# A change to a kernel

A Trainium2 kernel in raw Bass for eight cores. Each change is traced through the code before it is run; then its result is given, and at the end why.

## The inputs

From the reference program:

~~~python
D_MODEL = 1024
BATCH = 8
SEQ = 4096
DEPTH = 2
DEC_BATCH = 8
DEC_SEQ = 16
PAST_LEN = 1024
CHUNK = 64
N_EVEN = (DEPTH + 1) // 2
N_ODD = DEPTH // 2
MIX_W = D_MODEL // 2
PROJ_W = 5 * MIX_W
CONV_A_W = 31
CONV_B_W = 3
HEAD_DIM_C = 64
N_HEADS_C = MIX_W // HEAD_DIM_C
BAND_CHUNKS = 8
ATT_WINDOW = BAND_CHUNKS * CHUNK
BAND = ATT_WINDOW + CHUNK
REL_CLIP = 4 * CHUNK
SGU_CHUNK = 128
SGU_GROUPS = 4
SGU_GDIM = MIX_W // SGU_GROUPS
FFN_HIDDEN = ((8 * D_MODEL // 3 + 255) // 256) * 256
NEG_INF = -1e30
kernel_name = 'hybrid_streaming_conv_band_attn_sgu_step'
def setup_inputs(seed: int = 0) -> dict:
    key = jax.random.key(seed)
    ks = jax.random.split(key, 32)
    att_cache = min(ATT_WINDOW, PAST_LEN)
    def nrm(k, shape, scale):
        return jax.random.normal(k, shape, jnp.float32) * scale
    return {
        'x_prompt': nrm(ks[0], (BATCH, SEQ, D_MODEL), 1.0),
        'x_sample': nrm(ks[1], (DEC_BATCH, DEC_SEQ, D_MODEL), 1.0),
        'cache_conv_a': nrm(ks[2], (N_EVEN, DEC_BATCH, CONV_A_W - 1, MIX_W), 0.5),
        'cache_conv_b': nrm(ks[3], (N_EVEN, DEC_BATCH, CONV_B_W - 1, MIX_W), 0.5),
        'cache_k': nrm(ks[4], (N_ODD, DEC_BATCH, att_cache, N_HEADS_C, HEAD_DIM_C), 1.0),
        'cache_v': nrm(ks[5], (N_ODD, DEC_BATCH, att_cache, N_HEADS_C, HEAD_DIM_C), 1.0),
        'norm_mix_even': 1.0 + nrm(ks[6], (N_EVEN, D_MODEL), 0.1),
        'w_in_even': nrm(ks[7], (N_EVEN, D_MODEL, PROJ_W), D_MODEL ** -0.5),
        'conv_a_w': nrm(ks[8], (N_EVEN, CONV_A_W, MIX_W), CONV_A_W ** -0.5),
        'conv_a_b': nrm(ks[9], (N_EVEN, MIX_W), 0.01),
        'ln_a_g': 1.0 + nrm(ks[10], (N_EVEN, MIX_W), 0.1),
        'ln_a_b': nrm(ks[11], (N_EVEN, MIX_W), 0.01),
        'conv_b_w': nrm(ks[12], (N_EVEN, CONV_B_W, MIX_W), CONV_B_W ** -0.5),
        'w_out_even': nrm(ks[13], (N_EVEN, 2 * MIX_W, D_MODEL), (2 * MIX_W) ** -0.5),
        'norm_mix_odd': 1.0 + nrm(ks[14], (N_ODD, D_MODEL), 0.1),
        'w_in_odd': nrm(ks[15], (N_ODD, D_MODEL, PROJ_W), D_MODEL ** -0.5),
        'q_norm_g': 1.0 + nrm(ks[16], (N_ODD, HEAD_DIM_C), 0.1),
        'k_norm_g': 1.0 + nrm(ks[17], (N_ODD, HEAD_DIM_C), 0.1),
        'rel_bias': nrm(ks[18], (N_ODD, N_HEADS_C, 2 * REL_CLIP + 1), 0.1),
        'sgu_ln_g': 1.0 + nrm(ks[19], (N_ODD, MIX_W), 0.1),
        'sgu_ln_b': nrm(ks[20], (N_ODD, MIX_W), 0.01),
        'sgu_w': nrm(ks[21], (N_ODD, SGU_GROUPS, SGU_CHUNK, SGU_CHUNK), SGU_CHUNK ** -0.5),
        'sgu_b': 1.0 + nrm(ks[22], (N_ODD, SGU_GROUPS, SGU_CHUNK), 0.1),
        'w_out_odd': nrm(ks[23], (N_ODD, 2 * MIX_W, D_MODEL), (2 * MIX_W) ** -0.5),
        'norm_ffn': 1.0 + nrm(ks[24], (DEPTH, D_MODEL), 0.1),
        'w_gate_up': nrm(ks[25], (DEPTH, D_MODEL, 2 * FFN_HIDDEN), D_MODEL ** -0.5),
        'w_down': nrm(ks[26], (DEPTH, FFN_HIDDEN, D_MODEL), FFN_HIDDEN ** -0.5),
    }
~~~

## The kernel

This version passes the check below. Parts that the changes do not touch are left out, as marked.

~~~python
import os
from contextlib import ExitStack
import numpy as np
import concourse.bass as bass
import concourse.mybir as mybir
from concourse.bass_utils import run_bass_kernel_spmd
F32 = mybir.dt.float32
BF16 = mybir.dt.bfloat16
AF = mybir.ActivationFunctionType
ALU = mybir.AluOpType
AXX = mybir.AxisListType.X
D = 1024
TT = 512
SEQ = 4096
NS = 16
NPT = SEQ // TT
NEG = -30000.0
SLOT = 4096
KB = 12
# ... lines 20 to 24 left out
        self.psum = psum
# ... lines 26 to 29 left out
class Sched:
# ... lines 31 to 40 left out
    def tensor(self, name, nbytes, psum=False):
# ... lines 42 to 53 left out
        p0, base = (off // pstep, off % pstep)
# ... lines 55 to 141 left out
        need = {}
# ... lines 143 to 174 left out
    def add(self, eng, fn, rd, wr, cost):
        ids = self.deps(eng, rd, wr)
        w, start = self.waits(eng, ids)
        self.n[eng] += 1
        val = self.n[eng]
        self.t[eng] = start + cost
        ev = len(self.evs)
        self.evs.append((eng, val, start + cost, self.know[eng]))
        self.note(eng, ev, rd, wr)
        self.ops[eng].append((fn, w, eng, 1))
        return ev
    def dma(self, eng, fn, sem, rd, wr, us, issue=0.07, load=False):
        bs = self.batches.setdefault(sem, [])
        ids = self.deps("dma_" + sem, rd, wr)
        if bs and any(self.evs[i][:2] == (sem, len(bs) - 1) for i in self.deps("dma_" + sem, rd, [])):
            bs[-1]["closed"] = True
        extra = []
        if not bs or bs[-1]["closed"]:
            if bs:
                extra.append((sem, len(bs) - 1))
# ... lines 195 to 223 left out
        self.evs.append((sem, k, 0.0, None))
        self.note("dma_" + sem, ev, rd, wr)
        self.ops[eng].append((fn, w, sem, 16))
        return ev
class Seg:
    def __init__(self, reads=(), psum=True, slot=False, flag=None):
        self.reads = [x if isinstance(x, tuple) else (x, 0.0) for x in reads]
        self.psum = psum
        self.slot = slot
        self.flag = [] if flag is None else (list(flag) if isinstance(flag, list) else [flag])
class Thread:
    def __init__(self, name, gen):
        self.name = name
        self.gen = gen
        self.pos = 0
        self.seg = None
        self.done = False
    def step(self, val):
        try:
            self.seg = self.gen.send(val)
        except StopIteration:
            self.done = True
            self.seg = None
def build_program(n_tiles=NPT):
    nc = bass.Bass("TRN2", target_bir_lowering=False)
    S = Sched()
    def din(name, shape):
        return nc.dram_tensor(name, list(shape), F32, kind="ExternalInput").ap()
    def dout(name, shape):
        return nc.dram_tensor(name, list(shape), F32, kind="ExternalOutput").ap()
    xp = din("xp", [NPT, 128, 8, TT]); xs = din("xs", [128, 8, NS])
# ... lines 255 to 257 left out
    rb = din("rb", [8, 513]); slg = din("slg", [512]); slb = din("slb", [512])
    sw = din("sw", [128, 4, 128]); sb = din("sb", [1, 512]); w = din("w", [96, 128, 2048])
    yp = dout("yp", [NPT, 128, 8, TT]); ys = dout("ys", [128, 8, NS])
    cap = dout("cap", [128, 4, 30]); cbp = dout("cbp", [128, 4, 2])
    kp = dout("kp", [128, 4, 512]); vp = dout("vp", [512, 512])
    cas = dout("cas", [128, 4, 30]); cbs = dout("cbs", [128, 4, 2])
    ks = dout("ks", [128, 4, NS]); vs = dout("vs", [NS, 512]); svs = dout("svs", [NS, 512])
    ext_a = nc.dram_tensor("ext_a", [8, 512], F32, kind="Internal")
    ext_b = nc.dram_tensor("ext_b", [8, 128 * 513], F32, kind="Internal")
    S.tensor("ext_a", 4 * 8 * 512)
    S.tensor("ext_b", 64)
    with ExitStack() as es:
        def sb_t(name, shape, dt):
            S.tensor(name, int(np.prod(shape[1:])) * (4 if dt == F32 else 2))
            return es.enter_context(nc.sbuf_tensor(name, list(shape), dt))
        ps = es.enter_context(nc.psum_tensor("ps", [128, 8, 512], F32))
        S.tensor("ps", 16384, True)
        U = [sb_t("U%d" % i, [128, 8192], F32) for i in range(2)]
        xT = [sb_t("xT%d" % i, [128, 8, TT], F32) for i in range(2)]
        hT = [sb_t("hT%d" % i, [128, 8, TT], BF16) for i in range(2)]
        cat2 = [sb_t("cat%d" % i, [128, 4, TT], BF16) for i in range(2)]
        rs = [sb_t("rs%d" % i, [128, TT], F32) for i in range(2)]
        ring = sb_t("ring", [128, 9, 8, 256], BF16)
        kT = sb_t("kT", [128, 4, KB * 128], BF16)
        Vb = sb_t("Vb", [128, KB, 512], BF16)
        convW = sb_t("convW", [128, 128, 32], BF16)
        Tb = sb_t("Tb", [128, 3, 8, 128], BF16)
        ident = sb_t("ident", [128, 128], F32)
        identb = sb_t("identb", [128, 128], BF16)
        o1024 = sb_t("o1024", [128, 128], BF16)
        o512 = sb_t("o512", [128, 128], BF16)
        blk64 = sb_t("blk64", [128, 128], BF16)
        ones1 = sb_t("ones1", [128, 128], BF16)
        vecT = sb_t("vecT", [128, 72], F32)
        wsT = sb_t("wsT", [128, 4, 128], BF16)
        Bt = sb_t("Bt", [128, 4, 128], F32)
        hist_a = sb_t("hist_a", [128, 2, 4, 32], BF16)
        hist_b = sb_t("hist_b", [128, 2, 4, 8], F32)
        tailA = sb_t("tailA", [128, 4, 32], F32)
        eps6 = sb_t("eps6", [128, 8], F32)
        eps5 = sb_t("eps5", [128, 8], F32)
# ... lines 299 to 305 stand in the diff
        def bf16v(t, off, *shape):
            n = int(np.prod(shape))
            return shaped(t[:, off // 2:off // 2 + n], shape)
        def shaped(v, shape):
# ... lines 310 to 321 left out
        def pt(ap):
            return not isinstance(ap, (int, float, type(None)))
        def nel(ap):
            n = 1
# ... lines 326 to 331 stand in the diff
                if scale is not None:
                    kw["scale"] = scale
                if bias is not None:
# ... lines 335 to 341 stand in the diff
            return S.add("dve", lambda e: e.tensor_tensor(out=out, in0=in0, in1=in1, op=op), [in0, in1], [out], dcost(in0))
        def stt(out, in0, scalar, in1, op0, op1):
            rd = [in0, in1] + ([scalar] if pt(scalar) else [])
            return S.add("dve", lambda e: e.scalar_tensor_tensor(out=out, in0=in0, scalar=scalar, in1=in1, op0=op0, op1=op1),
                         rd, [out], dcost(in0, 1))
        def ts(out, in0, s1, s2, op0, op1=None, eng="dve"):
            def fn(e):
                if op1 is None:
                    return e.tensor_scalar(out=out, in0=in0, scalar1=s1, scalar2=None, op0=op0)
                return e.tensor_scalar(out=out, in0=in0, scalar1=s1, scalar2=s2, op0=op0, op1=op1)
            rd = [in0] + [x for x in (s1, s2) if pt(x)]
            return S.add(eng, fn, rd, [out], dcost(in0, 1))
        def cp(eng, out, in_):
            if eng == "act":
                return act(out, in_, AF.Copy)
            return S.add(eng, lambda e: e.tensor_copy(out=out, in_=in_), [in_], [out], dcost(in_))
        def memset(eng, out, val):
            return S.add(eng, lambda e: e.memset(out, val), [], [out], 0.1 + nel(out) / 960.0)
        def mm(out, lhsT, rhs, start, stop):
            n = nel(rhs)
            c = max(n / 2400.0, 0.03) * (4 if rhs.dtype == F32 else 1)
            small = lhsT.ap[0][1] <= 64 or nel(lhsT) <= 64
            if small:
                c = c * (0.3 if nel(lhsT) <= 32 else 0.55) + 0.005
            return S.add("pe", lambda e: e.matmul(out, lhsT, rhs, start=start, stop=stop), [lhsT, rhs], [out], c)
        def dma(eng, out, in_, sem, us=0.5, issue=None, load=False):
            if issue is None:
                issue = 0.9 if eng == "pool" else 0.1
            return S.dma(eng, lambda e: e.dma_start(out=out, in_=in_), sem, [in_], [out], us, issue, load)
        pairs_free = [0, 2, 4, 6]
        def p_release(b):
            pairs_free.append(b)
# ... lines 374 to 382 left out
        ring_bufs = list(range(7))
        users = {}
        def load_next():
            while len(loaded) < total and ring_bufs:
                g = len(loaded)
                s = ring_bufs.pop(0)
                nk = slot_k[g % NPS]
                dma("pool", ring[:, s, 0:nk, :], wv[g % NPS][:, 0:nk, :], "ring%d" % s, us=3.7 * nk / 8, load=True)
                loaded.append(s)
# ... lines 392 to 399 left out
        flags = set()
        class Lane:
            pass
        def mklane(i):
# ... lines 404 to 407 left out
            u, ub = U[i], Ub[i]
# ... lines 409 to 411 left out
            L.rep = [bf16v(ub, 12672 + 4160 * c, 4, 520) for c in range(4)]
            L.rep2 = [bf16v(ub, 12672 + 8320 * p, 2, 4, 520) for p in range(2)]
            L.acv = [f32v(u, 8320, 2, 512), f32v(u, 12672, 2, 512)]
            L.xbf = [bf16v(ub, 16832, 2, 512), bf16v(ub, 20992, 2, 512)]
            L.sqc = [bf16v(ub, 18880, 2, 512), bf16v(ub, 23040, 2, 512)]
# ... lines 417 to 436 stand in the diff
                        ("qg", 1), ("kg", 1)):
            VC[name] = row
            row += n
        def ws(L, inp, ks, flag=None, first=True, last=True, bank=None, halves=2):
            reads = [(inp(k), -0.43 * j) for j, k in enumerate(ks)] if L.NT > 64 else [(inp(k), 0.0) for k in ks]
            b, sl = yield Seg(reads, psum=first, slot=True, flag=flag)
            if not first:
                b = bank
            for j, k in enumerate(ks):
                for i in range(2):
                    mm(ps[:, b + i, 0:L.NT], ring[:, sl, k if first and last else j, i * 128:(i + 1) * 128], inp(k),
                       first and j == 0, last and j == len(ks) - 1)
            consume(L)
            return b
        def residual(L, b, p, sq):
            x2 = L.xT[:, 2 * p:2 * p + 2, :]
            tt(x2, ps[:, b:b + 2, 0:L.NT], x2, ALU.add)
# ... lines 454 to 468 stand in the diff
            for p in range(4):
                b = yield from ws(L, inp, [4, 5, 6, 7, 0, 1, 2, 3])
                residual(L, b, p, sq)
        def ffn(L, layer, sq):
            flags.add("late")
            for j in range(11):
                b = yield from ws(L, h_in(L), list(range(8)))
                act(L.stmp, ps[:, b:b + 2, 0:L.NT], AF.Silu)
                p_release(b)
# ... lines 478 to 493 stand in the diff
            for h, src in ((0, xbf), (1, sqc)):
# ... lines 495 to 510 stand in the diff
                        scale=vecT[:, VC["lag"] + c:VC["lag"] + c + 1], bias=vecT[:, VC["lab"] + c:VC["lab"] + c + 1])
        def conv_evac(L, b, p, acv, xbf, sqc):
            for i in range(2):
                c = 2 * p + i
                cabc = vecT[:, VC["cab"] + c:VC["cab"] + c + 1]
# ... lines 516 to 521 stand in the diff
            for i in range(2):
                c = 2 * p + i
                for k in range(3):
                    wk = vecT[:, VC["cbw"] + 4 * k + c:VC["cbw"] + 4 * k + c + 1]
# ... lines 526 to 529 left out
        def lane_l0(L, t):
            inp = h_in(L)
            ha, hb = hist_a[:, (t + 1) % 2, :, :], hist_b[:, (t + 1) % 2, :, :]
            na, nb = hist_a[:, t % 2, :, :], hist_b[:, t % 2, :, :]
            last = t == n_tiles - 1
            def glu(p):
# ... lines 536 to 539 left out
                c2 = slice(2 * p, 2 * p + 2)
# ... lines 541 to 546 left out
                if last:
                    tt(tailA[:, c2, 0:30], ps[:, b:b + 2, 482:512], L.sc[:, :, 482:512], ALU.mult)
                p_release(b)
                cp("dve", na[:, c2, 0:30], L.abuf[:, c2, 512:542])
                flags.add(("ha", t, p))
# ... lines 552 to 558 stand in the diff
                    c = 2 * p + i
                    for r in range(8):
# ... lines 561 to 567 stand in the diff
                p_release(b)
            def hslot(p):
                b = yield from ws(L, inp, list(range(8)), flag=("hb", t - 1, p) if t > 0 else None)
                c2 = slice(2 * p, 2 * p + 2)
                if t > 0:
                    cp("dve", L.z[:, :, 0:2], hb[:, c2, 0:2])
                else:
                    memset("dve", L.z[:, :, 0:2], 0.0)
                tt(L.z[:, :, 2:514], ps[:, b:b + 2, :], L.sc, ALU.mult)
                p_release(b)
                cp("dve", nb[:, c2, 0:2], L.z[:, :, 512:514])
                flags.add(("hb", t, p))
                conv3(L, p, L.z, L.sc)
            def bslot(p):
# ... lines 582 to 618 stand in the diff
            kb0 = 4 * t
            def as_seg():
                b, sl = yield Seg([L.hT[:, k, :] for k in range(8)], slot=True)
                for tb in range(4):
                    for k in range(8):
                        mm(ps[:, b + tb // 2, (tb % 2) * 256:(tb % 2) * 256 + 256], L.hT[:, k, tb * 128:(tb + 1) * 128],
# ... lines 625 to 657 stand in the diff
                cp("act", Vb[:, kb0 % KB:kb0 % KB + 4, h * 256:h * 256 + 256], src)
                if last:
# ... lines 660 to 666 stand in the diff
                    g = 2 * p + i
                    for tb in range(4):
                        mm(ps[:, b + i, tb * 128:(tb + 1) * 128], L.svn[:, tb, g * 128:(g + 1) * 128], wsT[:, g, :], True, True)
                for i in range(2):
                    g = 2 * p + i
                    stt(L.s_sb[:, i, :].rearrange("p (a b) -> p a b", a=4), ps[:, b + i, :].rearrange("p (a b) -> p a b", a=4),
                        vecT[:, VC["slg"] + g:VC["slg"] + g + 1], bcast(Bt[:, g, :], [[0, 4], [1, 128]]), ALU.mult, ALU.add)
                p_release(b)
# ... lines 675 to 680 stand in the diff
            def jbs_of(qb):
                return [jb for jb in range(5) if 4 * t + qb - 4 + jb >= 0]
            def scores(qb):
                q0 = qb * 128
                for ji, jb in enumerate(jbs_of(qb)):
                    k0 = ((4 * t + qb - 4 + jb) % KB) * 128
                    b, _ = yield Seg([L.qT[:, :, q0:q0 + 128], kT[:, :, k0:k0 + 128]], flag=["Tb"] + ([("kv", t - 1)] if t > 0 else []))
# ... lines 688 to 691 left out
                    for c in range(4):
                        for par in range(2):
                            pb = par * 64
                            mm(ps[:, b + par, c * 128:(c + 1) * 128], kT[pb:pb + 64, c, k0:k0 + 128], L.qT[pb:pb + 64, c, q0:q0 + 128],
                               jb < 2, jb < 2 or c == 3)
                    E = L.E[qb % 2][ji]
# ... lines 698 to 701 left out
            def pv(qb):
                jbs = jbs_of(qb)
                Es = L.E[qb % 2][0:len(jbs)]
                b, _ = yield Seg(Es + [Vb[:, (4 * t + qb - 4 + jb) % KB, :] for jb in jbs])
# ... lines 706 to 709 left out
                for c in range(4):
                    for ji, jb in enumerate(jbs):
                        blk = (4 * t + qb - 4 + jb) % KB
                        for par in range(2):
                            h = 2 * c + par
                            mm(ps[64 * par:64 * par + 64, b + 1, c * 128:(c + 1) * 128], Vb[:, blk, h * 64:(h + 1) * 64],
# ... lines 716 to 721 stand in the diff
            yield from scores(0)
            for qb in range(4):
                if qb < 3:
                    yield from scores(qb + 1)
                yield from pv(qb)
        def lane_gen(L, tiles):
# ... lines 728 to 738 stand in the diff
                yield from norm(L, VC["nmo"], L.hT)
                yield from lane_l1(L, t)
                yield from norm(L, VC["nf"] + 8, L.sqU)
                yield from ffn(L, 1, None)
        def mksample():
# ... lines 744 to 747 left out
            def pf(*shape):
                n = int(np.prod(shape)) * 4
                o = SMP[0]
                SMP[0] += n
                return f32v(SM, o, *shape)
            def pb(*shape):
                n = int(np.prod(shape)) * 2
                o = SMP[0]
                SMP[0] += (n + 31) // 32 * 32
                return bf16v(SMb, o, *shape)
            L.xT = pf(8, NS)
            L.rs = pf(NS)
            L.hT = pb(8, NS)
            L.cat2 = pb(4, NS)
            L.qT = pb(4, NS)
            L.kT = pb(4, NS)
# ... lines 764 to 770 stand in the diff
            rbv = ring[:, 7:9, :, :].rearrange("p a b c -> p (a b c)")
            L.stg = f32v(rf, 4096, 512)
            L.sV = bf16v(rbv, 6144, 512)
            L.svn = bf16v(rbv, 7168, 512)
            L.sab = f32v(rf, 0, 4, 48)
# ... lines 776 to 782 left out
            L.cawT = f32v(rf, 6144, 124)
            L.sq = bf16v(rbv, 7168, 8, NS)
            L.hid = bf16v(rbv, 0, 22, NS)
            L.stmp = f32v(rf, 704, 2, NS)
            L.slgB = f32v(rf, 0, 512)
# ... lines 788 to 793 stand in the diff
            dma("sp", L.xT, xs[:, :, :], "sx")
            dma("sp", L.sab[:, :, 0:30], cca[:, :, :], "sst")
            dma("sp", L.sz[:, :, 0:2], ccb[:, :, :], "sst")
            dma("sp", L.cawT, cawt[:, :], "sst")
            sq = L.sq
# ... lines 799 to 801 left out
            inp = h_in(L)
            al = list(range(8))
            for p in range(2):
                c2 = slice(2 * p, 2 * p + 2)
# ... lines 806 to 811 left out
                for i in range(2):
# ... lines 813 to 818 left out
                    dst = L.acv[p][:, i, :]
# ... lines 820 to 846 left out
            dma("sp", L.slgB[0:NT, :], bass.AP(tensor=slg.tensor, offset=0, ap=[[0, NT], [1, 512]]), "sx")
            dma("sp", L.slbB[0:NT, :], bass.AP(tensor=slb.tensor, offset=0, ap=[[0, NT], [1, 512]]), "sx")
# ... lines 849 to 856 left out
            for h in range(2):
                b = yield from as_seg(h == 0, b, h, 0)
                src, dst = ps[0:NT, b + h, 0:256], st6[0:NT, 2, 0, 6 * h:6 * h + 6]
                S.add("dve", lambda e, src=src, dst=dst: e.bn_stats(out=dst, in_=src), [src], [dst], 0.45)
            src, dst = st6[0:NT, 2, 0, 0:12], mv[0:NT, 2, 0, :]
# ... lines 862 to 864 left out
            ts(L.stg[0:NT, :].rearrange("p (a b) -> p a b", a=2), ps[0:NT, b:b + 2, 0:256],
               mv[0:NT, 2, 0, 0:1], rsd[0:NT, 2, 0:1], ALU.subtract, ALU.mult)
            p_release(b)
            cp("act", L.svn[0:NT, :], L.stg[0:NT, :])
            tt(L.stg[0:NT, :], L.stg[0:NT, :], L.slgB[0:NT, :], ALU.mult)
            tt(L.stg[0:NT, :], L.stg[0:NT, :], L.slbB[0:NT, :], ALU.add)
# ... lines 871 to 880 stand in the diff
                b = yield from as_seg(h == 0, b, h, 0)
            cp("act", L.sV[0:NT, :].rearrange("p (a b) -> p a b", a=2), ps[0:NT, b:b + 2, 0:256])
            cp("act", L.stg[0:NT, :].rearrange("p (a b) -> p a b", a=2), ps[0:NT, b:b + 2, 0:256])
            p_release(b)
            dma("sp", vs[:, :], L.stg[0:NT, :], "sst")
            for p in range(2):
                b, _ = yield Seg([L.svn[0:NT, :]], flag="pdone")
# ... lines 888 to 897 left out
            for jb in range(5):
                nk = 128 if jb < 4 else NT
                b, _ = yield Seg([L.qT, L.kT], flag="Tb")
# ... lines 901 to 933 left out
        lanes = [mklane(0), mklane(1)]
        smp = mksample()
        u1, u1b = U[1], Ub[1]
        swT = f32v(u1, 1024, 4, 128)
# ... lines 938 to 953 stand in the diff
        memset("dve", o512[:, :], 1.0 / 512)
        memset("dve", ones1[:, :], 1.0)
        memset("dve", onesf, 1.0)
# ... lines 957 to 976 stand in the diff
                      [swT[:, g, :]], [swm[:, g, :]], 0.4)
            cp("dve", wsT[:, :, :], swm)
            b, _ = yield Seg([swm, sbr[0:1, :]])
            mm(ps[:, b, :], onesf, swm.rearrange("p a b -> p (a b)"), True, True)
            mm(ps[:, b + 1, :], onesf[0:1, :], sbr[0:1, :], True, True)
            cp("dve", Bt[:, :, :], ps[:, b + 1, :].rearrange("p (a b) -> p a b", a=4))
            for g in range(4):
# ... lines 984 to 990 stand in the diff
                    dst = Tb[:, jb, par * 4:(par + 1) * 4, :]
                    S.dma("pool", lambda e, src=src, dst=dst: e.dma_start(out=dst, in_=src), "tb", [ext_b.ap()[0:1, 0:8]], [dst], 2.0, 0.9)
            memset("pool", Tb[64:128, 2, :, 0:64], NEG)
            flags.add("Tb")
        thP = Thread("P", prologue_gen())
        thA = Thread("A", lane_gen(lanes[0], list(range(0, n_tiles, 2))))
        thB = Thread("B", lane_gen(lanes[1], list(range(1, n_tiles, 2))))
# ... lines 998 to 1019 stand in the diff
                if seg.slot and th.pos >= len(loaded):
                    continue
                t = S.ready(seg.reads)
                if seg.slot:
                    t = max(t, S.ready([(ring[:, loaded[th.pos], 0:1, :], 0.0)]))
                b = None
# ... lines 1026 to 1032 stand in the diff
                    rank = 1
                elif th is thS:
                    rank = 2 if th.pos <= min(thA.pos, thB.pos + 1) else 4
                elif thA.done or thB.done:
                    rank = 3
# ... lines 1038 to 1041 left out
            t, rank, th, b = min((c for c in cand if c[0] <= t0 + 0.15), key=lambda c: c[1])
            seg = th.seg
            if seg.psum:
                pairs_free.remove(b)
            th.step((b, loaded[th.pos] if seg.slot else None))
# ... lines 1047 to 1052 stand in the diff
                fin.append((sem, len(bs) - 1))
        for e in ("pe", "act", "dve", "pool"):
            fin.append((e, S.n[e]))
        S.ops["sp"].append((lambda e: e.nop(), fin, None, 0))
# ... lines 1057 to 1060 left out
        for k in S.batches:
            sems[k] = es.enter_context(nc.semaphore("d_" + k))
        with nc.Block() as block:
            waited = {e: set() for e in ENG}
            for eng in ENG:
                for fn, waits, sig, inc in S.ops[eng]:
                    for ch, val in waits:
                        if ch in waited:
                            waited[ch].add(val)
            rank_of = {e: {v: i + 1 for i, v in enumerate(sorted(waited[e]))} for e in ENG}
            def emit(handle, eng):
                seen = {}
                n = 0
                for fn, waits, sig, inc in S.ops[eng]:
# ... lines 1075 to 1115 left out
    def put(m, c0, k0=0, nk=8):
# ... lines 1117 to 1120 left out
    for layer in range(2):
# ... lines 1122 to 1174 left out
~~~

## The check

Each version is built for the chip and then run in the instruction-level simulator with its race detector on. The run must end, and the outputs must be finite and agree with the reference within bounds. A version can fail by a data race, a semaphore race, a deadlock, NaN or inf, wrong values, a read of memory that it has not written, or a refusal by the build. The simulator fills memory that was never written with NaN and refuses most reads of bytes that still belong to an earlier tile.

## Change 1, to the kernel above

~~~diff
--- before.py
+++ after.py
@@ -299,7 +299,7 @@
         st6 = sb_t("st6", [128, 3, 4, 16], F32)
         mv = sb_t("mv", [128, 3, 4, 2], F32)
         rsd = sb_t("rsd", [128, 3, 8], F32)
-        SM = sb_t("SM", [128, 560], F32)
+        SM = sb_t("SM", [128, 560 + 16 + 512], F32)
         def f32v(t, off, *shape):
             n = int(np.prod(shape))
             return shaped(t[:, off // 4:off // 4 + n], shape)
@@ -326,6 +326,8 @@
             for st, cnt in ap.ap[1:]:
                 n *= cnt
             return n
+        TABLE = {AF.Exp: 0, AF.Ln: 0, AF.Silu: 1, AF.Sigmoid: 2}
+        state = {"table": None}
         def act(out, in_, func, scale=None, bias=None):
             def fn(e):
                 kw = {}
@@ -335,7 +337,12 @@
                     kw["bias"] = bias
                 return e.activation(out=out, in_=in_, func=func, **kw)
             rd = [in_] + [x for x in (scale, bias) if pt(x)]
-            return S.add("act", fn, rd, [out], 0.19 + nel(out) * 0.000833 + 0.09 * (len(rd) - 1))
+            cost = 0.19 + nel(out) * 0.000833 + 0.09 * (len(rd) - 1)
+            table = TABLE.get(func)
+            if table is not None and table != state["table"]:
+                state["table"] = table
+                cost += 1.28
+            return S.add("act", fn, rd, [out], cost)
         def dcost(ap, n=0):
             return 0.16 + nel(ap) / 960.0 + 0.06 * n
         def tt(out, in0, in1, op):
@@ -417,20 +424,28 @@
             L.aout = bf16v(ub, 16832, 4, 512)
             L.tmp = f32v(u, 29312, 512)
             L.hid = bf16v(ub, 0, 22, 512)
+            L.yst = [f32v(u, 22528, 2, 512), f32v(u, 26624, 2, 512)]
+            L.x3 = hT[i].bitcast(F32)[:, 0:4, :].rearrange("p a b -> p (a b)").rearrange("p (a b) -> p a b", a=2)
+            L.sqx = [cat2[i][:, 0:2, :], cat2[i][:, 2:4, :], hT[i][:, 4:6, :], hT[i][:, 6:8, :]]
             L.stmp = f32v(u, 22528, 2, 512)
             L.sqU = bf16v(ub, 0, 8, 512)
             L.qT = bf16v(ub, 0, 4, 512)
             L.svn = bf16v(ub, 4096, 4, 512)
             L.s_sb = f32v(u, 8192, 2, 512)
             L.rsn = f32v(u, 12288, 2, 512)
-            L.sqt = bf16v(ub, 16384, 2, 512)
+            L.sqt = [bf16v(ub, 16384, 2, 512), bf16v(ub, 18432, 2, 512)]
             L.rden = f32v(u, 18432, 512)
+            L.svr = f32v(u, 20480, 4, 512)
+            L.qg = [f32v(u, 28672, 2, 512), f32v(u, 20480, 2, 512)]
             L.E = [[bf16v(ub, o + 2048 * j, 1024) for j in range(5)] for o in (20480, 4096)]
-            L.kf = f32v(u, 20480, 2, 512)
             L.vst = f32v(u, 28672, 4, 256)
             return L
+        def spawn(gen):
+            th = Thread("side", gen)
+            threads.append(th)
+            th.step(None)
         def load_x(L, t, p):
-            dma("sp", L.xT[:, 2 * p:2 * p + 2, :], xp[t, :, 2 * p:2 * p + 2, :], "x%d_%d" % (L.i, p), us=2.5)
+            dma("sp", L.xT[:, 2 * p:2 * p + 2, :], xp[t, :, 2 * p:2 * p + 2, :], "x%d_%d" % (L.i, p), us=4.0)
         VC = {}
         row = 0
         for name, n in (("nme", 8), ("nmo", 8), ("nf", 16), ("cab", 4), ("lag", 4), ("lab", 4), ("cbw", 12), ("slg", 4), ("slb", 4),
@@ -454,15 +469,29 @@
             p_release(b)
             if sq is not None:
                 act(sq[:, 2 * p:2 * p + 2, :], x2, AF.Square)
-        def norm(L, gcol, sq):
-            b, _ = yield Seg([(sq[:, c, :], -0.2 * c) for c in range(8)], flag="pdone" if L.i == 1 else None)
+        def norm_stats(L, sq):
+            b, _ = yield Seg([(sq(c), -0.2 * c) for c in range(8)], flag="pdone" if L.i == 1 else None)
             for c in range(8):
-                mm(ps[:, b, 0:L.NT], o1024[:, :], sq[:, c, :], c == 0, c == 7)
+                mm(ps[:, b, 0:L.NT], o1024[:, :], sq(c), c == 0, c == 7)
             act(L.rs[:, :], ps[:, b, 0:L.NT], AF.Ln, bias=eps6[:, 0:1])
             act(L.rs[:, :], L.rs[:, :], AF.Exp, scale=-0.5)
             p_release(b)
+        def norm_apply(L, gcol):
+            yield Seg([L.rs[:, :], L.xT[:, :, :]], psum=False)
             for c in range(8):
                 stt(L.hT[:, c, :], L.rs[:, :], vecT[:, gcol + c:gcol + c + 1], L.xT[:, c, :], ALU.mult, ALU.mult)
+        def norm(L, gcol, sq):
+            yield from norm_stats(L, lambda c: sq[:, c, :])
+            yield from norm_apply(L, gcol)
+        def xnorm(L, t, first):
+            if not first:
+                yield Seg([L.x3], psum=False)
+                act(L.sqx[3], L.x3, AF.Square)
+            for p in range(4 if first else 3):
+                yield Seg([L.xT[:, 2 * p:2 * p + 2, :]], psum=False, flag=("xl", t, p))
+                act(L.sqx[p], L.xT[:, 2 * p:2 * p + 2, :], AF.Square)
+            yield from norm_stats(L, lambda c: L.sqx[c // 2][:, c % 2, :])
+            flags.add(("ns", t))
         def h_in(L):
             return lambda k: L.hT[:, k, :]
         def outproj(L, inp, sq):
@@ -478,16 +507,23 @@
                 b = yield from ws(L, h_in(L), list(range(8)))
                 tt(L.hid[:, 2 * j:2 * j + 2, :], ps[:, b:b + 2, 0:L.NT], L.stmp, ALU.mult)
                 p_release(b)
+            if layer == 1 and not L.smp and L.next is not None:
+                dma("sp", L.x3, xp[L.next, :, 6:8, :], "x%d_3" % L.i, us=4.0)
+                spawn(xnorm(L, L.next, False))
             for p in range(4):
                 b = None
                 for si, (k0, nk) in enumerate(((0, 8), (8, 7), (15, 7))):
                     b = yield from ws(L, lambda k: L.hid[:, k, :], list(range(k0, k0 + nk)), first=si == 0, last=si == 2, bank=b)
-                residual(L, b, p, sq)
                 if layer == 1 and not L.smp:
-                    c2 = slice(2 * p, 2 * p + 2)
-                    dma("sp", yp[L.t, :, c2, :], L.xT[:, c2, :], "y%d_%d" % (L.i, p), us=2.5)
-                    if p > 0 and L.next is not None:
-                        load_x(L, L.next, p - 1)
+                    x2 = L.xT[:, 2 * p:2 * p + 2, :]
+                    tt(L.yst[p % 2], ps[:, b:b + 2, :], x2, ALU.add)
+                    p_release(b)
+                    dma("sp", yp[L.t, :, 2 * p:2 * p + 2, :], L.yst[p % 2], "y%d_%d" % (L.i, p), us=3.5)
+                    if p < 3 and L.next is not None:
+                        load_x(L, L.next, p)
+                        flags.add(("xl", L.next, p))
+                else:
+                    residual(L, b, p, sq)
         def ln_conv(L, acv, xbf, sqc, aout, tmp):
             NT = L.NT
             b, _ = yield Seg([x[:, i, :] for x in xbf + sqc for i in range(2)])
@@ -495,16 +531,21 @@
                 for c in range(4):
                     mm(ps[:, b + h, 0:NT], o512[:, :], src[c // 2][:, c % 2, :], c == 0, c == 3)
             act(tmp, ps[:, b, 0:NT], AF.Square)
+            yield Seg([tmp], psum=False)
             stt(tmp, ps[:, b + 1, 0:NT], 1.0, tmp, ALU.mult, ALU.subtract)
             for p in range(2):
                 mean = bcast(ps[:, b, 0:NT], [[0, 2], [1, NT]])
                 tt(acv[p], acv[p], mean, ALU.subtract)
+            yield Seg([tmp], psum=False)
             act(L.rs[:, :], tmp, AF.Ln, bias=eps5[:, 0:1])
             act(L.rs[:, :], L.rs[:, :], AF.Exp, scale=-0.5)
             p_release(b)
             rs2 = bcast(L.rs[:, :], [[0, 2], [1, NT]])
+            yield Seg([L.rs[:, :]], psum=False)
             for p in range(2):
                 tt(acv[p], acv[p], rs2, ALU.mult)
+            for p in range(2):
+                yield Seg([acv[p]], psum=False)
                 for i in range(2):
                     c = 2 * p + i
                     act(aout[:, c, :], acv[p][:, i, :], AF.Silu,
@@ -516,6 +557,7 @@
                 act(acv[p][:, i, :], ps[:, b + i, 0:L.NT], AF.Identity, bias=cabc)
                 act(sqc[p][:, i, :], ps[:, b + i, 0:L.NT], AF.Square, bias=cabc)
             p_release(b)
+            yield Seg([acv[p]], psum=False)
             cp("dve", xbf[p], acv[p])
         def conv3(L, p, z, sc):
             NT = L.NT
@@ -552,7 +594,7 @@
                 for s in range(4):
                     for j in range(4):
                         dma("sp", L.rep2[p][32 * s:32 * s + 32, :, j, :], L.abuf[32 * j:32 * j + 32, c2, 8 * s:8 * s + 520],
-                            "rep%d_%d" % (L.i, p), us=0.2)
+                            "rep%d_%d" % (L.i, p), us=2.5)
             def conv(p):
                 b, _ = yield Seg([L.rep2[p].rearrange("p a b c -> p (a b c)")], flag="convW")
                 for i in range(2):
@@ -561,7 +603,7 @@
                         for j in range(4):
                             mm(ps[32 * j:32 * j + 32, b + i, :], convW[:, (c * 4 + j) * 8 + r, :], L.rep[c][:, j, r:r + 512],
                                r == 0, r == 7)
-                conv_evac(L, b, p, L.acv, L.xbf, L.sqc)
+                yield from conv_evac(L, b, p, L.acv, L.xbf, L.sqc)
             def cslot():
                 b = yield from ws(L, inp, list(range(8)))
                 act(L.sc, ps[:, b:b + 2, :], AF.Copy)
@@ -582,37 +624,45 @@
                 b = yield from ws(L, inp, list(range(8)))
                 tt(L.cat2[:, 2 * p:2 * p + 2, :], ps[:, b:b + 2, :], L.sc, ALU.mult)
                 p_release(b)
+            def conv_side():
+                yield from conv(0)
+                yield from conv(1)
+                yield from ln_conv(L, L.acv, L.xbf, L.sqc, L.aout, L.tmp)
+                flags.add(("aout", t))
             yield from glu(0)
             yield from glu(1)
-            yield from cslot()
-            yield from conv(0)
-            yield from hslot(0)
-            yield from bslot(0)
-            yield from conv(1)
-            yield from cslot()
-            yield from ln_conv(L, L.acv, L.xbf, L.sqc, L.aout, L.tmp)
-            yield from hslot(1)
-            yield from bslot(1)
+            spawn(conv_side())
+            for p in range(2):
+                yield from cslot()
+                yield from hslot(p)
+                yield from bslot(p)
             if last:
                 dma("sp", cap[:, :, :], tailA[:, :, 0:30], "outa")
                 dma("sp", cbp[:, :, :], nb[:, :, 0:2], "outb")
+            yield Seg(psum=False, flag=("aout", t))
             yield from outproj(L, lambda k: L.aout[:, k, :] if k < 4 else L.cat2[:, k - 4, :], L.hT)
-        def headnorm(L, b, g, out, rsn, sqt, kf=None):
+        def headnorm(L, b, g, out, qg, sqt, tag, kf=None, dst=None):
             NT = L.NT
             act(sqt, ps[:, b:b + 2, 0:NT], AF.Square)
-            b2, _ = yield Seg([sqt])
-            for i in range(2):
-                mm(ps[:, b2 + i, 0:NT], blk64[:, :], sqt[:, i, :], True, True)
-            act(rsn, ps[:, b2:b2 + 2, 0:NT], AF.Ln, bias=eps6[:, 0:1])
-            p_release(b2)
-            act(rsn, rsn, AF.Exp, scale=-0.5)
-            gv = vecT[:, VC[g]:VC[g] + 1]
-            if kf is None:
-                stt(out, ps[:, b:b + 2, 0:NT], gv, rsn, ALU.mult, ALU.mult)
-            else:
-                stt(kf, ps[:, b:b + 2, 0:NT], gv, rsn, ALU.mult, ALU.mult)
-                cp("dve", out, kf)
+            ts(qg, ps[:, b:b + 2, 0:NT], vecT[:, VC[g]:VC[g] + 1], None, ALU.mult)
             p_release(b)
+            def side():
+                b2, _ = yield Seg([sqt])
+                for i in range(2):
+                    mm(ps[:, b2 + i, 0:NT], blk64[:, :], sqt[:, i, :], True, True)
+                act(L.rsn, ps[:, b2:b2 + 2, 0:NT], AF.Ln, bias=eps6[:, 0:1])
+                p_release(b2)
+                act(L.rsn, L.rsn, AF.Exp, scale=-0.5)
+                yield Seg([L.rsn, qg], psum=False)
+                if kf is None:
+                    tt(out, qg, L.rsn, ALU.mult)
+                else:
+                    tt(kf, qg, L.rsn, ALU.mult)
+                    cp("dve", out, kf)
+                    if dst is not None:
+                        dma("sp", dst, kf, "outk", us=3)
+                flags.add(tag)
+            spawn(side())
         def lane_l1(L, t):
             inp = h_in(L)
             last = t == n_tiles - 1
@@ -625,33 +675,35 @@
                            ring[:, sl, k, :], k == 0, k == 7)
                 consume(L)
                 return b
-            bs = []
             for h in range(2):
                 b = yield from as_seg()
-                bs.append(b)
+                act(L.svr[:, :, h * 256:h * 256 + 256], ps[:, b:b + 2, :].rearrange("p a b -> p (a b)").rearrange("p (a b) -> p a b", a=4),
+                    AF.Copy)
+                p_release(b)
+            def sv_side():
+                yield Seg([L.svr], psum=False)
                 for tb in range(4):
-                    src = ps[:, b + tb // 2, (tb % 2) * 256:(tb % 2) * 256 + 256]
-                    dst = st6[:, L.i, tb, 6 * h:6 * h + 6]
-                    S.add("dve", lambda e, src=src, dst=dst: e.bn_stats(out=dst, in_=src), [src], [dst], 0.45)
-            for tb in range(4):
-                src, dst = st6[:, L.i, tb, 0:12], mv[:, L.i, tb, :]
-                S.add("dve", lambda e, src=src, dst=dst: e.bn_aggr(out=dst, in_=src), [src], [dst], 0.18)
-            act(rsd[:, L.i, 0:4], mv[:, L.i, :, 1], AF.Ln, bias=eps5[:, 0:1])
-            act(rsd[:, L.i, 0:4], rsd[:, L.i, 0:4], AF.Exp, scale=-0.5)
-            for h in range(2):
+                    src, dst = L.svr[:, tb, :], st6[:, L.i, tb, 0:6]
+                    S.add("dve", lambda e, src=src, dst=dst: e.bn_stats(out=dst, in_=src), [src], [dst], 0.7)
                 for tb in range(4):
-                    ts(L.svn[:, tb, h * 256:h * 256 + 256], ps[:, bs[h] + tb // 2, (tb % 2) * 256:(tb % 2) * 256 + 256],
-                       mv[:, L.i, tb, 0:1], rsd[:, L.i, tb:tb + 1], ALU.subtract, ALU.mult)
-                p_release(bs[h])
-            for p in range(2):
-                b = yield from ws(L, inp, list(range(8)))
-                yield from headnorm(L, b, "qg", L.qT[:, 2 * p:2 * p + 2, :], L.rsn, L.sqt)
+                    src, dst = st6[:, L.i, tb, 0:6], mv[:, L.i, tb, :]
+                    S.add("dve", lambda e, src=src, dst=dst: e.bn_aggr(out=dst, in_=src), [src], [dst], 0.18)
+                yield Seg([mv[:, L.i, :, :]], psum=False)
+                act(rsd[:, L.i, 0:4], mv[:, L.i, :, 1], AF.Ln, bias=eps5[:, 0:1])
+                act(rsd[:, L.i, 0:4], rsd[:, L.i, 0:4], AF.Exp, scale=-0.5)
+                yield Seg([rsd[:, L.i, 0:4]], psum=False)
+                for tb in range(4):
+                    ts(L.svn[:, tb, :], L.svr[:, tb, :], mv[:, L.i, tb, 0:1], rsd[:, L.i, tb:tb + 1], ALU.subtract, ALU.mult)
+                flags.add(("svn", t))
+            spawn(sv_side())
             k0 = (kb0 % KB) * 128
             for p in range(2):
-                b = yield from ws(L, inp, list(range(8)))
-                yield from headnorm(L, b, "kg", kT[:, 2 * p:2 * p + 2, k0:k0 + 512], L.rsn, L.sqt, L.kf if last else None)
-                if last:
-                    dma("sp", kp[:, 2 * p:2 * p + 2, :], L.kf, "outk", us=3)
+                b = yield from ws(L, inp, list(range(8)), flag=("svn", t) if p == 1 else None)
+                headnorm(L, b, "qg", L.qT[:, 2 * p:2 * p + 2, :], L.qg[p], L.sqt[p], ("q", t, p))
+            for p in range(2):
+                b = yield from ws(L, inp, list(range(8)), flag=("q", t, p))
+                headnorm(L, b, "kg", kT[:, 2 * p:2 * p + 2, k0:k0 + 512], L.qg[p], L.sqt[p], ("k", t, p),
+                         L.qg[p] if last else None, kp[:, 2 * p:2 * p + 2, :] if last else None)
             for h in range(2):
                 b = yield from as_seg()
                 src = ps[:, b:b + 2, :].rearrange("p a b -> p (a b)").rearrange("p (a b) -> p a b", a=4)
@@ -660,7 +712,7 @@
                     cp("dve", L.vst, src)
                     dma("sp", vp.rearrange("(a p) n -> p a n", p=128)[:, :, h * 256:(h + 1) * 256], L.vst, "outv", us=3)
                 p_release(b)
-            flags.add(("kv", t))
+            flags.add(("v", t))
             for p in range(2):
                 b, _ = yield Seg([L.svn], flag="pdone")
                 for i in range(2):
@@ -675,6 +727,8 @@
                 b = yield from ws(L, inp, list(range(8)))
                 tt(L.cat2[:, 2 * p:2 * p + 2, :], ps[:, b:b + 2, :], L.s_sb, ALU.mult)
                 p_release(b)
+            yield Seg(psum=False, flag=[("q", t, 0), ("q", t, 1), ("k", t, 0), ("k", t, 1)])
+            flags.add(("kv", t))
             yield from attention(L, t)
             yield from outproj(L, lambda k: L.hT[:, k, :] if k < 4 else L.cat2[:, k - 4, :], L.sqU)
         def attention(L, t):
@@ -716,6 +770,7 @@
                                Es[ji][:, par * 512 + c * 128:par * 512 + (c + 1) * 128], ji == 0, ji == n - 1)
                 act(L.rden, ps[:, b, :], AF.Ln)
                 act(L.rden, L.rden, AF.Exp, scale=-1.0)
+                yield Seg([L.rden], psum=False)
                 tt(L.hT[:, 0:4, qb * 128:(qb + 1) * 128], ps[:, b + 1, :].rearrange("p (a b) -> p a b", a=4),
                    L.rden.rearrange("p (a b) -> p a b", a=4), ALU.mult)
                 p_release(b)
@@ -728,11 +783,14 @@
             for n, t in enumerate(tiles):
                 L.next = tiles[n + 1] if n + 1 < len(tiles) else None
                 L.t = t
-                if n > 0:
-                    load_x(L, t, 3)
-                for p in range(4):
-                    act(L.hT[:, 2 * p:2 * p + 2, :], L.xT[:, 2 * p:2 * p + 2, :], AF.Square)
-                yield from norm(L, VC["nme"], L.hT)
+                if n == 0:
+                    for p in range(4):
+                        flags.add(("xl", t, p))
+                    yield from xnorm(L, t, True)
+                else:
+                    yield Seg(psum=False, flag=("ns", t))
+                    act(L.xT[:, 6:8, :], L.x3, AF.Copy)
+                yield from norm_apply(L, VC["nme"])
                 yield from lane_l0(L, t)
                 yield from norm(L, VC["nf"], L.hT)
                 yield from ffn(L, 0, L.hT)
@@ -764,7 +822,7 @@
             L.kf = pf(4, NS)
             L.s_sb = pf(2, NS)
             L.rsn = pf(2, NS)
-            L.sqt = pb(2, NS)
+            sqt0 = pb(2, NS)
             L.aout = pb(4, NS)
             assert SMP[0] <= 2240, SMP[0]
             rf = ringf[:, 7:9, :, :].rearrange("p a b c -> p (a b c)")
@@ -788,6 +846,8 @@
             L.slbB = f32v(rf, 2048, 512)
             L.E = [bf16v(rbv, 256 * j, 128) for j in range(5)]
             L.rden = f32v(rf, 1280, 4 * NS)
+            L.qg = [f32v(rf, 1536, 2, NS), f32v(rf, 1664, 2, NS)]
+            L.sqt = [sqt0, bf16v(rbv, 1792, 2, NS)]
             return L
         def sample_gen(L):
             NT = NS
@@ -871,10 +931,11 @@
             dma("sp", svs[:, :], L.stg[0:NT, :], "sst")
             for p in range(2):
                 b = yield from ws(L, inp, al)
-                yield from headnorm(L, b, "qg", L.qT[:, 2 * p:2 * p + 2, :], L.rsn, L.sqt)
+                headnorm(L, b, "qg", L.qT[:, 2 * p:2 * p + 2, :], L.qg[p], L.sqt[p], ("sq", p))
             for p in range(2):
-                b = yield from ws(L, inp, al)
-                yield from headnorm(L, b, "kg", L.kT[:, 2 * p:2 * p + 2, :], L.rsn, L.sqt, L.kf[:, 2 * p:2 * p + 2, :])
+                b = yield from ws(L, inp, al, flag=("sq", p))
+                headnorm(L, b, "kg", L.kT[:, 2 * p:2 * p + 2, :], L.qg[p], L.sqt[p], ("sk", p), L.kf[:, 2 * p:2 * p + 2, :])
+            yield Seg(psum=False, flag=[("sk", 0), ("sk", 1)])
             dma("sp", ks[:, :, :], L.kf, "soutk")
             b = None
             for h in range(2):
@@ -938,16 +999,15 @@
         swm = f32v(u1, 3072, 4, 128)
         onesf = f32v(u1, 5120, 128)
         sbr = f32v(u1, 5632, 512)
-        rbx = f32v(u1, 7680, 512)
-        rbe = f32v(u1, 9728, 512)
+        rbe = f32v(SM, 2304, 512)
         m32 = f32v(u1, 11776, 32)
         cawP = f32v(u1, 12288, 128)
-        for p in range(4):
-            load_x(lanes[0], 0, p)
+        def first_x(L, t):
+            for p in range(4):
+                c2 = slice(2 * p, 2 * p + 2)
+                dma("pool", L.xT[:, c2, :], xp[t, :, c2, :], "x%d_%d" % (L.i, p), us=2.7, load=True)
+        first_x(lanes[0], 0)
         dma("sp", vecT[:, :], vec[:, :], "cst")
-        memset("pool", ident[:, :], 1.0)
-        S.add("pool", lambda e: e.affine_select(out=ident[:, :], in_=ident[:, :], pattern=[[-1, 128]], compare_op=ALU.is_equal,
-                                                fill=0.0, base=0, channel_multiplier=1), [ident[:, :]], [ident[:, :]], 0.4)
         memset("dve", o1024[:, :], 1.0 / 1024)
         memset("dve", eps6[:, :], 1e-6)
         memset("dve", eps5[:, :], 1e-5)
@@ -957,20 +1017,18 @@
         memset("dve", blk64[:, :], 0.0)
         memset("dve", blk64[0:64, 0:64], 1.0 / 64)
         memset("dve", blk64[64:128, 64:128], 1.0 / 64)
-        cp("dve", identb[:, :], ident[:, :])
         def prologue_gen():
-            yield Seg([cawP], psum=False)
+            memset("pool", ident[:, :], 1.0)
+            S.add("pool", lambda e: e.affine_select(out=ident[:, :], in_=ident[:, :], pattern=[[-1, 128]], compare_op=ALU.is_equal,
+                                                    fill=0.0, base=0, channel_multiplier=1), [ident[:, :]], [ident[:, :]], 0.4)
+            yield Seg([cawP, ident[:, :]], psum=False)
+            cp("dve", identb[:, :], ident[:, :])
             tt(m32, ident[:, 0:32], ident[:, 32:64], ALU.add)
             tt(m32, m32, ident[:, 64:96], ALU.add)
             tt(m32, m32, ident[:, 96:128], ALU.add)
             tt(convW[:, :, :], bcast(m32, [[0, 128], [1, 32]]), bcast(cawP, [[1, 128], [0, 32]]), ALU.mult)
             flags.add("convW")
-            ts(rbe[0:8, 0:384], rbx[0:8, 0:384], rbx[0:8, 383:384], 8.0, ALU.subtract, ALU.mult)
-            memset("dve", rbe[0:8, 384:512], 0.0)
-            dma("sp", ext_a.ap()[:, :], rbe[0:8, :], "ex")
-            S.dma("sp", lambda e: e.dma_start(out=bass.AP(tensor=ext_b, offset=0, ap=[[128 * 513, 8], [513, 128], [1, 512]]),
-                                              in_=bass.AP(tensor=ext_a, offset=0, ap=[[512, 8], [0, 128], [1, 512]])),
-                  "ex", [ext_a.ap()[:, :]], [ext_b.ap()[0:1, 0:8]], 20.0)
+            yield Seg([swT], psum=False)
             for g in range(4):
                 S.add("pool", lambda e, g=g: e.affine_select(out=swm[:, g, :], in_=swT[:, g, :], pattern=[[1, 128]],
                                                              compare_op=ALU.is_ge, fill=0.0, base=0, channel_multiplier=-1),
@@ -984,7 +1042,16 @@
                 stt(Bt[:, g, :], ps[:, b, g * 128:(g + 1) * 128], vecT[:, VC["slb"] + g:VC["slb"] + g + 1], Bt[:, g, :], ALU.mult, ALU.add)
             p_release(b)
             flags.add("pdone")
-            yield Seg([wsT[:, :, :]], psum=False, flag="late")
+            yield Seg(psum=False, flag="late")
+            dma("sp", rbe[0:8, 0:384], rb[:, 129:513], "cst3")
+            yield Seg([rbe[0:8, 0:384]], psum=False)
+            ts(rbe[0:8, 0:384], rbe[0:8, 0:384], rbe[0:8, 383:384], 8.0, ALU.subtract, ALU.mult)
+            memset("dve", rbe[0:8, 384:512], 0.0)
+            dma("sp", ext_a.ap()[:, :], rbe[0:8, :], "ex")
+            S.dma("sp", lambda e: e.dma_start(out=bass.AP(tensor=ext_b, offset=0, ap=[[128 * 513, 8], [513, 128], [1, 512]]),
+                                              in_=bass.AP(tensor=ext_a, offset=0, ap=[[512, 8], [0, 128], [1, 512]])),
+                  "ex", [ext_a.ap()[:, :]], [ext_b.ap()[0:1, 0:8]], 25.0)
+            yield Seg([ext_b.ap()[0:1, 0:8]], psum=False)
             for jb in range(3):
                 for par in range(2):
                     src = bass.AP(tensor=ext_b, offset=par * 128 * 513 + 127 + (2 - jb) * 128, ap=[[512, 128], [2 * 128 * 513, 4], [1, 128]])
@@ -998,22 +1065,23 @@
         thS = Thread("S", sample_gen(smp))
         lanes[0].th, lanes[1].th, smp.th = thA, thB, thS
         threads = [thP, thA, thB, thS]
+        ring_bufs[:] = [0, 1, 2]
         load_next()
-        for th in (thA, thS):
+        first_x(lanes[1], 1)
+        ring_bufs.extend([3, 4, 5, 6])
+        for th in (thS, thP):
             th.step(None)
         dma("sp", cawP, cawp[:, :], "cst1")
         dma("sp", swT, sw[:, :, :], "cst2")
         dma("sp", sbr[0:1, :], sb[:, :], "cst2")
-        dma("sp", rbx[0:8, 0:384], rb[:, 129:513], "cst2")
-        for p in range(4):
-            load_x(lanes[1], 1, p)
-        for th in (thP, thB):
+        load_next()
+        for th in (thA, thB):
             th.step(None)
-        while not all(th.done for th in threads):
+        while threads:
             cand = []
             for th in threads:
                 seg = th.seg
-                if seg is None or any(f not in flags for f in seg.flag):
+                if any(f not in flags for f in seg.flag):
                     continue
                 if seg.psum and not pairs_free:
                     continue
@@ -1026,7 +1094,8 @@
                 if seg.psum:
                     b = p_pick()
                     t = max(t, S.free_at(ps[:, b:b + 2, :]))
-                t = max(t, S.t["pe"])
+                if seg.psum or seg.slot:
+                    t = max(t, S.t["pe"])
                 if th is thP:
                     rank = 0
                 elif not seg.slot:
@@ -1047,6 +1116,7 @@
             if th is thS and th.done:
                 ring_bufs.extend([7, 8])
                 load_next()
+            threads[:] = [x for x in threads if not x.done]
         fin = []
         for sem, bs in S.batches.items():
             if not sem.startswith("ring"):
~~~

### Trace

1. Hunks in order.
 - `SM` grows from 560 to 1088 fp32 columns.
 - `act` gains a table-cost term, which affects scheduling only.
 - `mklane` adds `yst`, `x3`, `sqx`, `svr`, a second `sqt` and two `qg`, and drops `kf`.
 - `spawn` appends side threads.
 - `norm` splits into stats and apply, and `xnorm` is new.
 - `ffn` writes results through `yst` and prefetches x.
 - `ln_conv` and `conv_evac` gain yields.
 - `rep` DMA costs change.
 - `lane_l0` moves conv and LN to `conv_side`.
 - `headnorm` evacuates to `qg` and finishes in `side()`.
 - `lane_l1` copies sv to `svr`, with flags "svn", "q", "k", "v" and "kv".
 - `pv` yields before the division, and `lane_gen` reads `x3`.
 - The sample lane gets `qg` and `sqt`.
 - The prologue moves `rbe` into `SM`, and first loads go on the pool queue.
 - The main loop prunes done threads.

2. Is there room for `SM`? The change is 528 × 4 = 2112 bytes per partition. All `sb_t` calls between `ps` and `SM` are printed, so the sum can be formed in bytes.
 - `U` 65536, `xT` 32768, `hT` 16384, `cat2` 8192, `rs` 4096: 126976.
 - `ring` 9·8·256·2 = 36864: 163840.
 - `kT` 12288 and `Vb` 12288: 188416.
 - `convW` 8192 and `Tb` 6144: 202752.
 - `ident` 512, five 256-byte constants 1280: 204544.
 - `vecT` 288, `wsT` 1024, `Bt` 2048: 207904.
 - `hist_a` 512, `hist_b` 256, `tailA` 512, two eps 64: 209248.
 - `st6` 768, `mv` 96, `rsd` 96: 210208.
 - `SM` before, 2240: 212448. `SM` after, 4352: 214560.

3. What is the limit? The Trainium skill's page "SBUF — State Buffer" gives 224 KiB active per partition less 16 KiB of DMA-descriptor scratch, about 208 KiB, which is 212992 bytes. The old total leaves 544 bytes, so the passing kernel fits. The new total is 1568 bytes over. Does anything shrink to pay for it? The diff removes `L.kf` and `rbx`, but both are views into `U`, not allocations. `ring` keeps nine slots, and no other `sb_t` changes. The constructor `bass.Bass("TRN2", target_bir_lowering=False)` asks for no smaller scratch, and the kernel issues pool DMAs, which need that scratch. The usable space is stated as approximately 208 KiB, so some doubt about the exact allocator bound remains. On the stated size, the allocation of `SM`, the last one, does not fit.

4. Is the `rbe` view itself inside the new `SM`? It starts at byte 2304 and takes 2048, ending at 4352, exactly the size. The sample lane's part is held by `assert SMP[0] <= 2240`, so the two are disjoint.

5. Lane layout in layer 1. `svr` covers 20480 to 28672, `qg[0]` 28672 to 32768, and `qg[1]` 20480 to 24576. `qg[1]` overlaps `svr`, but its first writer is the q slot with p = 1, gated on `("svn", t)`. That flag is added after the last read of `svr`. `sqt[1]`, 18432 to 20480, overlaps `rden`; attention starts only after all q and k flags. These close.

6. Is `rsn` protected between side threads? `L.rsn` is a single buffer at 12288. A side emits `act(L.rsn, ..., AF.Ln...)` and the Exp, then does `yield Seg([L.rsn, qg], psum=False)`, and only afterwards emits `tt(out, qg, L.rsn, ALU.mult)`. Slot q p = 1 at tile t spawns one side; slot k p = 0 needs only `("q", t, 0)` and may spawn another while q p = 1 is unfinished. Take the q1 matmuls ending at 3.4 µs and the k0 slot following, ending at 6.8. The k0 Square enters ACT before q1's Ln, ending near 7.9. The q1 Exp ends near 10, so k0's first segment can be emitted first. It overwrites `rsn`, and q1 then multiplies by k0's scales. Recorded dependencies follow emission order, so no race is reported; the values are wrong. An intervening slot of the other lane can avoid it in a given case, so this depends on the modelled schedule. No flag excludes it in any tile.

7. `vst` on the last tile occupies 28672 to 32768, which is also `qg[0]`. The V slot has no `("k", t, 0)` flag, so `cp("dve", L.vst, src)` could be emitted before k0's side reads `qg[0]`. Two slots lie between, about 6.8 µs, so it is less likely than step 6.

8. x prefetch. `x3` is `hT` blocks 0 to 3, 4096 bytes, viewed as 2×512 fp32. The DMA is emitted after the eleven gate/up pairs that read `hT`. Blocks 4 to 7 and `cat2` hold the squares. The copy to `xT[:, 6:8, :]` follows the p = 3 output addition in the same thread. `yst` at 22528 and 26624 clears `hid`, which ends at 22528, and it reuses `stmp` after its last reader. The flags `("xl", next, p)` for p = 0, 1, 2 are all added in `ffn`. This closes.

9. Can `conv_side` collide with the lane? `acv[1]` at 12672 overlaps `rep2[0]`, but conv(0) precedes conv(1) in one generator. `aout` at 16832 overlaps `xbf[0]` and `sqc[0]`, written after the mean matmuls. `outproj` waits for `("aout", t)`. The places of `sc`, `z` and `abuf` are in left-out lines.

10. Could bank pairs deadlock? `ln_conv` and `pv` hold a pair across yields, but those yields use `psum=False` and no flag, so they always proceed. `headnorm` releases its pair before spawning. Pruning happens after each step, outside the candidate loop. No hang shows.

11. Operands. `bn_stats` reads 512 SBUF columns into six values, and `ts(qg, ps..., None, ALU.mult)` takes one PSUM tensor and a pointer scalar. GpSimd touches only SBUF in the moved prologue lines. Nothing illegal appears.

12. Weighing. The space excess is met first, at build, on every schedule: 214560 bytes against 212992. If the allocator allowed more, the unguarded `rsn` would most likely give wrong values. The forecast is a refusal by the build for lack of SBUF space.

Verdict before the run: the build refuses it (chance of passing: 14 in 100).

### Result

The version was refused by the build.

~~~text
AssertionError: ran out of SBUF while allocating tensor SM (dt.float32[128, 1088]); need 4352B, have 2624B (base=226720, top=229344)
  line 1182, in kernel: _CACHE[NPT] = build_program(NPT)
  line 302, in build_program: SM = sb_t("SM", [128, 560 + 16 + 512], F32)
  line 272, in sb_t: return es.enter_context(nc.sbuf_tensor(name, list(shape), dt))
~~~

## Trying a fix

Steps 2 and 3 found this. `SM` with 1088 columns needs the message's 4352B; 2624B remain between its base and top, so 1728B are missing. Only `rbe` uses the added columns. `Tb` can hold its 2048 bytes, because nothing writes or reads `Tb` until `rbe` has gone through `ext_a` into `ext_b`.

~~~diff
--- before.py
+++ after.py
@@ -300,5 +300,5 @@
         mv = sb_t("mv", [128, 3, 4, 2], F32)
         rsd = sb_t("rsd", [128, 3, 8], F32)
-        SM = sb_t("SM", [128, 560 + 16 + 512], F32)
+        SM = sb_t("SM", [128, 560], F32)
         def f32v(t, off, *shape):
             n = int(np.prod(shape))
@@ -1000,5 +1000,5 @@
         onesf = f32v(u1, 5120, 128)
         sbr = f32v(u1, 5632, 512)
-        rbe = f32v(SM, 2304, 512)
+        rbe = Tb.bitcast(F32)[:, 0:1, :, :].rearrange("p a b c -> p (a b c)")
         m32 = f32v(u1, 11776, 32)
         cawP = f32v(u1, 12288, 128)
~~~

`SM` returns to 2240 bytes, which fits in 2624. The fp32 view of one `Tb` block is 8 × 64 = 512 columns, and the writes of `Tb` follow the read of `rbe` through `ext_b`. The main risk is the fault that the refusal hid: step 6's single `L.rsn`, shared by side threads. It would give wrong values, and the modelled times make that overlap likely. Step 7's `L.vst` is a smaller risk. Chance of passing: 36 in 100.

The patched version stopped with an error in the simulator.

~~~text
RuntimeError: Attempt to update semaphore #107 d_x0_3 but it's being used by a software dma
~~~

### A second try, on top of the first

The space fault is gone, and a fault that it hid now shows. `d_x0_3` is semaphore #107, for sem name `x0_3`. `first_x` makes it software-DMA-owned by loading lane 0's p = 3 from `pool`. The new `L.x3` prefetch in `ffn` then updates the same name from `sp`. `load_x` repeats the mixture for p = 0 to 2, in both lanes. The two kinds of DMA need separate names, and renaming inside `first_x` serves all eight while keeping both issuing queues. No other printed name is shared by `pool` and `sp`. Steps 6 and 7 stay open and are closed here too: each `side()` waits for its predecessor's tag before it may write `L.rsn`, and on the last tile the V slots wait for `("k", t, 0)` before `L.vst` covers `L.qg[0]`.

~~~diff
--- before.py
+++ after.py
@@ -647,6 +647,7 @@
             ts(qg, ps[:, b:b + 2, 0:NT], vecT[:, VC[g]:VC[g] + 1], None, ALU.mult)
             p_release(b)
+            prev, L.hn = getattr(L, "hn", None), tag
             def side():
-                b2, _ = yield Seg([sqt])
+                b2, _ = yield Seg([sqt], flag=prev)
                 for i in range(2):
                     mm(ps[:, b2 + i, 0:NT], blk64[:, :], sqt[:, i, :], True, True)
@@ -705,4 +706,6 @@
                 headnorm(L, b, "kg", kT[:, 2 * p:2 * p + 2, k0:k0 + 512], L.qg[p], L.sqt[p], ("k", t, p),
                          L.qg[p] if last else None, kp[:, 2 * p:2 * p + 2, :] if last else None)
+            if last:
+                yield Seg(psum=False, flag=("k", t, 0))
             for h in range(2):
                 b = yield from as_seg()
@@ -1006,5 +1009,5 @@
             for p in range(4):
                 c2 = slice(2 * p, 2 * p + 2)
-                dma("pool", L.xT[:, c2, :], xp[t, :, c2, :], "x%d_%d" % (L.i, p), us=2.7, load=True)
+                dma("pool", L.xT[:, c2, :], xp[t, :, c2, :], "fx%d_%d" % (L.i, p), us=2.7, load=True)
         first_x(lanes[0], 0)
         dma("sp", vecT[:, :], vec[:, :], "cst")
~~~

Every `x` name is now updated from `sp` alone, and the new names from `pool` alone. Eight more semaphores should fit, though the full count rests on lines left out. The chained flags point only to earlier sides, and a waiting side holds no bank pair, so they add no cycle. What remains is the unprinted places of `sc`, `z` and `abuf` beside `conv_side`, and how the left-out part of `S.dma` treats `load`. Chance of passing: 62 in 100.

The patched version passed the check.

The runs confirm the space repair and the renaming; the patched version passed, though it was not run on a chip. The patch cures both faults met. Forecast 1's "the fault that the refusal hid" was first the semaphore, not `L.rsn`. No run tested the tag chain or the `L.vst` wait alone. The chain gives up overlap between `side()` threads; a second `L.rsn` at bytes 24576 to 28672, free after `svr`, is another place.

## Why change 1 failed

Two rules decide the case. The first is the allocator's bound, which agrees in size with the 208 KiB that the Trainium skill's page "SBUF — State Buffer" gives after the scratch. The message's base holds 16512 bytes that the named tensors do not cover, which fits the 16 KiB scratch plus 128 bytes. The top lies 32 bytes under 224 KiB. Before the change `rbe` and `rbx` were views into `U[1]`, which needed no space of their own.

The second comes from the simulator: a semaphore in use by a software DMA may not be updated by another kind of operation. The same skill's page on DMA makes a DMA from GpSimd software-generated and one from SP hardware-generated. Before the change the first loads and the later ones both went through `load_x` on `sp`, so each `x` semaphore had one kind of DMA. The change moved the first loads to `pool` and left the names as they were. The build stopped first, so the message about the semaphore could appear only once the space was mended.

On a chip. The build refuses this version, so no program exists and nothing reaches a chip.

The trace in hindsight. Steps 2 and 3 decided it, and the sum of 214560 bytes recounts correctly. Step 3's margins are off: "leaves 544 bytes" should be 384, and "1568 bytes over" should be 1728. Its limit rested on the approximate 208 KiB; the result settles the doubt about the bound, which is 212832 bytes for these tensors.

Step 8 ended with "This closes", but it followed bytes and flags and not the semaphore names. Step 1 had noted that the first loads move to the pool queue, and no step compared their names with those of the prefetch.

The version after the first try stopped on the semaphore, and the patched version excludes both the overlap of `rsn` in step 6 and that of `vst` in step 7. Step 9 left `sc`, `z` and `abuf` open on left-out lines.

To carry over. When a change widens an SBUF tensor in a nearly full kernel, add all allocations per partition in bytes and compare with the usable size. Views dropped from an existing tensor free no space. When a change moves a DMA to another queue, check which other DMAs use its semaphore, since software and hardware DMAs need separate ones.
